# A change to a kernel

A Trainium2 kernel in Tile. Each change is traced through the code before it is run; then its result is given, and at the end why.

## The inputs

From the reference program:

~~~python
D_MODEL = 1024
BATCH = 1
SEQ = 2048
DEPTH = 1
N_MIXERS = 3
N_RWKV = (DEPTH + 2) // N_MIXERS
N_RET = (DEPTH + 1) // N_MIXERS
N_MOBA = DEPTH // N_MIXERS
RWKV_HEAD = 64
RWKV_HEADS = D_MODEL // RWKV_HEAD
RWKV_DECAY_LORA = 64
RWKV_AAA_LORA = 64
RWKV_GATE_LORA = 160
RWKV_GN_EPS = 64e-5
RET_HEADS = 4
RET_QK_DIM = D_MODEL // RET_HEADS
RET_V_DIM = 2 * D_MODEL // RET_HEADS
RET_CHUNK = 128
RET_ROPE_BASE = 10000.0
RET_GN_EPS = 1e-5
MOBA_HEADS = 16
MOBA_HEAD_DIM = D_MODEL // MOBA_HEADS
MOBA_BLOCK = 256
MOBA_TOPK = 3
MOBA_Q_CHUNK = 16
FFN_DIM = 2816
CONV_WIDTH = 3
LN_EPS = 1e-5
DEEPNORM_ALPHA = (2 * DEPTH) ** 0.25
DEEPNORM_BETA = (8 * DEPTH) ** -0.25
kernel_name = 'hybrid_rwkv7_retnet_moba_convffn'
~~~

The reference program's inputs, by name, type and shape:

~~~text
x: float32 [1, 2048, 1024]
rwkv_mix: float32 [1, 6, 1024]
rwkv_w_rkv: float32 [1, 3, 1024, 1024]
rwkv_w0: float32 [1, 1024]
rwkv_w1: float32 [1, 1024, 64]
rwkv_w2: float32 [1, 64, 1024]
rwkv_a0: float32 [1, 1024]
rwkv_a1: float32 [1, 1024, 64]
rwkv_a2: float32 [1, 64, 1024]
rwkv_g1: float32 [1, 1024, 160]
rwkv_g2: float32 [1, 160, 1024]
rwkv_k_k: float32 [1, 1024]
rwkv_k_a: float32 [1, 1024]
rwkv_r_k: float32 [1, 16, 64]
rwkv_gn_g: float32 [1, 1024]
rwkv_gn_b: float32 [1, 1024]
rwkv_w_o: float32 [1, 1024, 1024]
ret_w_in: float32 [0, 1024, 6144]
ret_gn_g: float32 [0, 2048]
ret_gn_b: float32 [0, 2048]
ret_w_o: float32 [0, 2048, 1024]
moba_w_qkv: float32 [0, 1024, 3072]
moba_w_o: float32 [0, 1024, 1024]
ffn_w_in: float32 [1, 1024, 5632]
ffn_conv_w: float32 [1, 3, 5632]
ffn_conv_b: float32 [1, 5632]
ffn_w_out: float32 [1, 2816, 1024]
ln1_g: float32 [1, 1024]
ln1_b: float32 [1, 1024]
ln2_g: float32 [1, 1024]
ln2_b: float32 [1, 1024]
~~~

## The kernel

This version passes the check below. Parts that the changes do not touch are left out, as marked.

~~~python
import heapq
import math
from collections import deque
from contextlib import ExitStack
import numpy as np
import concourse.bass as bass
import concourse.tile as tile
from concourse import mybir
F32 = mybir.dt.float32
F32R = mybir.dt.float32r
I32 = mybir.dt.int32
AF = mybir.ActivationFunctionType
OP = mybir.AluOpType
PSUM = bass.MemoryType.PSUM
DRAM = bass.MemoryType.DRAM
T, D, FF = 2048, 1024, 2816
NT = T // 128
KD = D // 128
# ... lines 19 to 27 left out
class Plan:
    def __init__(self, slots, fifo=False):
        self.free = dict(slots)
        self.fifo = fifo
        self.nodes = []
    def add(self, eng, dur, prio, fn, deps=(), take=(), give=(), lat=None):
        n = Node()
        n.eng, n.dur, n.prio, n.fn = eng, dur, prio, fn
        n.lat = {"PE": 0.2, "ACT": 0.25, "DVE": 0.13, "SP": 2.3}[eng] if lat is None else lat
        n.take, n.give = take, give
        n.deps = [d for d in deps if d is not None]
        n.outs, n.left, n.start = [], len(n.deps), None
        for d in n.deps:
            d.outs.append(n)
        self.nodes.append(n)
        return n
# ... lines 44 to 73 left out
                        out.append(n)
                        cnt += 1
                        heapq.heappush(ev, (now + n.dur, cnt, "e", n))
                        cnt += 1
                        heapq.heappush(ev, (now + n.dur + n.lat, cnt, "d", n))
                        break
                    skipped.append(x)
                for x in skipped:
                    heapq.heappush(q, x)
            if not ev:
                raise RuntimeError(f"no group can start: {self.free}")
            now = ev[0][0]
            while ev and ev[0][0] <= now + 1e-9:
                _, _, kind, n = heapq.heappop(ev)
                if kind == "d":
                    for s in n.give:
                        self.free[s] += 1
                    for m in n.outs:
                        m.left -= 1
                        if not m.left:
                            heapq.heappush(ready.setdefault(m.eng, []), (m.prio, idx[id(m)], m))
        self.span = now
        return out
class K:
    def __init__(self, tc, a, dbg=None):
        self.tc, self.nc, self.a, self.dbg = tc, tc.nc, a, dbg
        self.plan_only = False
    def ld(self, out, in_):
        return self.nc.sync.dma_start(out, in_)
    st = ld
    def mv(self, out, in_):
        return self.nc.gpsimd.dma_start(out, in_)
    def split(self, H, L, x):
        self.nc.scalar.activation(H, x, AF.Copy)
        self.nc.vector.tensor_tensor(L, x, H, op=OP.subtract)
    def mm3(self, ps, lH, lL, rH, rL, start, stop):
        nc = self.nc
        nc.tensor.matmul(ps, lH, rH, start=start, stop=False)
        nc.tensor.matmul(ps, lH, rL, start=False, stop=False)
# ... lines 113 to 123 stand in the diff
            nc.vector.scalar_tensor_tensor(out if i == 2 else y, w, 1.5, y, op0=OP.add, op1=OP.mult)
    def run(self, phases="ASWF", scratch=None):
        tc, nc, a = self.tc, self.nc, self.a
        with ExitStack() as ctx:
            dram = ctx.enter_context(tc.tile_pool(name="dram", bufs=1, space=DRAM))
            self.S = {}
            mk = scratch or (lambda shape, name: dram.tile(shape, F32, name=name))
            for t in range(NT):
                for q in ("vc", "vg", "gnbg", "Y"):
                    self.S[q, t] = mk([128, D], f"{q}_{t}")
                self.S["gs", t] = mk([128, 2, D], f"gs_{t}")
                for h in range(2):
                    s = mk([129, 5, 512], f"in_{t}_{h}")
                    self.S["in", t, h] = s[1:129]
                    for i, q in enumerate(("r", "kp", "kkn", "b", "th")):
                        self.S[q, t, h] = s[0:128, i] if q == "kkn" else s[1:129, i]
                    self.S["kk0", t, h] = s[128:129, 2]
                    c = slice(h * 512, h * 512 + 512)
                    for q in ("vc", "vg", "gnbg", "Y"):
                        self.S[q, t, h] = self.S[q, t][:, c]
                    self.S["gateg", t, h] = self.S["gs", t][:, 0, c]
                    self.S["svbg", t, h] = self.S["gs", t][:, 1, c]
            self.x1T = [dram.tile([128, KD, 512], F32, name=f"x1T_{b}") for b in range(T // 512)]
            self.xn1 = [dram.tile([128, D], F32, name=f"xn1_{t}") for t in range(NT)]
            self.NU = [dram.tile([64, 1024], F32, name=f"NU_{t}") for t in range(NT)]
            self.XD = [dram.tile([64, 1024], F32, name=f"XD_{t}") for t in range(NT)]
            top = ctx.enter_context(tc.tile_pool(name="top", bufs=1))
            self.ident = top.tile([128, 128], F32, name="ident")
            self.ld(self.ident, a["c_ident"])
            if "A" in phases:
                self.phase_a()
            if "S" in phases:
                self.phase_s()
            if "W" in phases:
# ... lines 158 to 165 stand in the diff
            E = lambda **kw: ctx.enter_context(tc.tile_pool(**kw))
            o = self.TA
            sl = o["slots"]
            cst = E(name="a_cst", bufs=1)
            wp = E(name="a_w", bufs=1)
            xp = E(name="a_x", bufs=sl["xT"])
            xh = E(name="a_xh", bufs=sl["xh"])
            wk = E(name="a_wk", bufs=2)
            sm = E(name="a_sm", bufs=2)
            pg = E(name="a_pg", bufs=sl["pg"], space=PSUM)
            ph = E(name="a_ph", bufs=sl["ph"], space=PSUM)
            plp = E(name="a_pl", bufs=sl["pl"], space=PSUM)
            TT = nc.vector.tensor_tensor
            STT = nc.vector.scalar_tensor_tensor
            CP = lambda out, in_, **kw: nc.scalar.activation(out, in_, AF.Copy, **kw)
            v8 = lambda ap: ap.rearrange("p (h i) -> p h i", i=64)
            bc8 = lambda ap: ap.unsqueeze(2).to_broadcast([128, 8, 64])
            ctx.enter_context(tc.manual_schedule())
            W = lambda tag: wk.tile([128, 512], F32, name=tag, tag=tag, bufs=sl[tag])
            pl = self.plan_a = Plan({**sl, **{f"W{h}{k}": 1 for h in range(2) for k in range(KD)}}, fifo=True)
            mb = lambda n: n * 4 / 2 ** 20
            def dma(prio, n, fn, deps=(), **kw):
                return pl.add("SP", max(0.5, 2.6 * mb(n)), prio, fn, deps, lat=2.2, **kw)
            mix = cst.tile([128, 6, KD], F32, name="mix")
            mix1 = cst.tile([128, 6, KD], F32, name="mix1")
            hid2s = [cst.tile([128, 256], F32R, name=f"hid2_{i}") for i in range(2)]
            junk = cst.tile([128, 64], F32, name="junk")
            def f_mix():
                self.ld(mix, a["mixT"])
            def f_init():
                nc.vector.tensor_scalar(mix1, mix, -1.0, 1.0, op0=OP.mult, op1=OP.add)
            def f_ones():
                ones = wk.tile([128, 256], F32, name="ones", tag="z", bufs=1)
                nc.vector.memset(ones, 1.0)
                for h2 in hid2s:
                    nc.vector.tensor_copy(h2[64:128], ones[64:128])
            n_mix = pl.add("DVE", 0.1, -100, f_init, [dma(-100, 6 * KD * 128, f_mix)])
            n_ones = pl.add("DVE", 0.7, -40, f_ones)
            C = {}
            prev = {}
            for sw, (q, wi, mm, ml) in enumerate((("k", 1, 2, 4), ("v", 2, 3, 5), ("r", 0, 0, 1))):
                base = sw * NT // 2 * o["g"]
                wt = base + o["wt"]
                M1 = 224 if q == "v" else 128
                l1 = a[{"k": "a1d", "v": "g1d", "r": "w1d"}[q]]
                def staged(prio, n, src, shape, tag="stg", **kw):
# ... lines 212 to 215 left out
                    return ref, dma(prio, n, fn, take=("stg",) + kw.get("take", ()))
                def two(prio, ref, n_ld, d, fH, fL, deps=()):
                    n1 = pl.add("ACT", 0.52 * d, prio, fH, [n_ld] + list(deps))
                    return pl.add("DVE", 0.6 * d, prio, fL, [n1], give=("stg",))
                l1n = []
                for k2 in range(KD // 2):
                    ref, n = staged(wt + 0.1 * k2 - 10, 256 * M1, l1[:, 2 * k2:2 * k2 + 2], [128, 2, M1],
                                    take=("l1",) if k2 == 0 else ())
                    def fH(ref=ref, k2=k2, sw=sw, M1=M1):
                        if k2 == 0:
                            for x in "HL":
                                C["l1" + x, sw] = cst.tile([128, KD, 224], F32R, name=f"l1{x}", tag=f"l1{x}")
                        CP(C["l1H", sw][:, 2 * k2:2 * k2 + 2, 0:M1], ref["t"])
# ... lines 229 to 231 left out
                    l1n.append(two(wt + 0.1 * k2 - 10, ref, n, M1 / 256, fH, fL, l1n[-1:]))
                wn = {}
                def weights(h):
                    for k in range(KD):
                        pr = wt + 0.1 * k + 10 * h
                        ref, n = staged(pr, 128 * 512, a["w_rkv"][wi, k * 128:(k + 1) * 128, h * 512:(h + 1) * 512],
                                        [128, 512], take=(f"W{h}{k}",))
                        def fH(ref=ref, h=h, k=k, sw=sw):
                            for x in "HL":
                                C[x, h, k, sw] = wp.tile([128, 512], F32R, name=f"W{x}{h}{k}")
                            CP(C["H", h, k, sw], ref["t"])
# ... lines 243 to 247 left out
                for h in range(2):
                    c = slice(h * 512, h * 512 + 512)
                    pr = wt + 5 + 10 * h
                    def alloc2(sw=sw):
                        C["l2", sw] = [cst.tile([128, D], F32R, name=f"l2{x}", tag=f"l2{x}") for x in "ABC"]
                    if q == "v":
                        ref, n = staged(pr, 128 * 512, a["g2"][0:128, c], [128, 512], take=() if h else ("l2",))
                        def fH(ref=ref, h=h, c=c, sw=sw, alloc2=alloc2):
                            if h == 0:
                                alloc2()
                            CP(C["l2", sw][0][:, c], ref["t"])
                        def fL(ref=ref, c=c, sw=sw):
                            TT(C["l2", sw][1][:, c], ref["t"], C["l2", sw][0][:, c], op=OP.subtract)
                        l2n.append(two(pr, ref, n, 1, fH, fL, l2n[-1:]))
                        ref, n = staged(pr + 0.1, 96 * 512, a["g2r"][:, c], [96, 512])
                        def fH(ref=ref, c=c, sw=sw):
                            CP(C["l2", sw][2][0:96, c], ref["t"])
                        def fL(ref=ref, c=c, sw=sw):
                            g = C["l2", sw][2]
                            TT(g[64:96, c], ref["t"][64:96], g[64:96, c], op=OP.subtract)
                        l2n.append(two(pr + 0.1, ref, n, 1, fH, fL, l2n[-1:]))
                    else:
                        nm = "a2" if q == "k" else "w2"
                        ref, n = staged(pr, 128 * 512, a[nm + "d"][:, c], [128, 512], take=() if h else ("l2",))
                        def fA(ref=ref, h=h, c=c, sw=sw, alloc2=alloc2):
                            if h == 0:
                                alloc2()
                            CP(C["l2", sw][0][:, c], ref["t"])
                        nA = pl.add("ACT", 0.52, pr, fA, [n] + l2n[-1:], give=("stg",))
                        ref, n = staged(pr + 0.1, 128 * 512, a[nm + "s"][:, c], [128, 512])
                        def fz(ref=ref):
                            ref["z"] = wk.tile([128, 512], F32R, name="l2z", tag="z", bufs=1)
                            CP(ref["z"], ref["t"])
                        def fB(ref=ref, c=c, sw=sw):
                            TT(C["l2", sw][1][:, c], ref["t"], ref["z"], op=OP.subtract)
                        def fb(ref=ref, c=c, sw=sw):
                            CP(C["l2", sw][1][64:65, c], ref["t"][64:65])
                        n1 = pl.add("ACT", 0.52, pr + 0.1, fz, [n, nA, n_ones], take=("z",))
                        n2 = pl.add("DVE", 0.6, pr + 0.1, fB, [n1], give=("z",))
                        l2n.append(pl.add("ACT", 0.4, pr + 0.1, fb, [n2], give=("stg",)))
                weights(1)
                rows = {"k": ("k_k", "k_a"), "v": ("gn_g", "gn_b"), "r": ("r_k",)}[q]
                def f_rows(sw=sw, rows=rows):
                    for i, nm in enumerate(rows):
                        C[nm] = cst.tile([128, D], F32, name=f"row_{nm}", tag=f"row{i}")
                        self.ld(C[nm], bc_rows(a[nm]))
                n_row = dma(wt + 8, 2 * 128 * D, f_rows, take=("row",))
                users = []
                G = T // 256
                for g in range(G):
                    gb = base + g * o["g"]
                    last = g == G - 1
                    X = {}
                    def f_x(X=X, g=g):
                        X["xT"] = xT = xp.tile([128, KD, 257], F32, name="xT")
                        if g == 0:
                            nc.gpsimd.memset(xT[:, :, 0:1], 0.0)
                            self.ld(xT[:, :, 1:257], a["xT"][:, :, 0:256])
                        else:
                            self.ld(xT, a["xT"][:, :, g * 256 - 1:g * 256 + 256])
                    n_x = dma(gb + o["ml"] + o["ldp"], 128 * KD * 257, f_x, take=("xT",))
                    def prep(tag, mi, pr, fin=(), X=X, n_x=n_x):
                        out = []
                        for u in range(4):
                            def f_t(u=u):
                                x = X[tag, u] = xp.tile([128, 2, 256], F32, name="xi", bufs=sl["xi"])
                                for j in range(2):
                                    k = u * 2 + j
                                    CP(x[:, j], X["xT"][:, k, 1:257], scale=mix1[:, mi, k:k + 1])
                            def f_xi(u=u):
                                x = X[tag, u]
                                for j in range(2):
                                    k = u * 2 + j
                                    STT(x[:, j], X["xT"][:, k, 0:256], mix[:, mi, k:k + 1], x[:, j],
                                        op0=OP.mult, op1=OP.add)
                            def f_H(u=u):
                                H = xh.tile([128, 2, 256], F32R, name="xiH")
                                L = xh.tile([128, 2, 256], F32R, name="xiL")
                                X[tag + "s", u] = (H, L)
                                CP(H, X[tag, u])
                            def f_L(u=u):
                                H, L = X[tag + "s", u]
                                TT(L, X[tag, u], H, op=OP.subtract)
                            p = pr + 0.2 * u
                            n1 = pl.add("ACT", 0.64, p, f_t, [n_x, n_mix] + out[-1:] * (u > 2), take=("xi",))
                            n2 = pl.add("DVE", 0.72, p, f_xi, [n1], give=fin if u == 3 else ())
                            n3 = pl.add("ACT", 0.52, p, f_H, [n2], take=("xh",))
                            out.append(pl.add("DVE", 0.6, p, f_L, [n3], give=("xi",)))
                        return out
                    pn = prep("l", ml, gb + o["ml"])
                    def f_l1(X=X, sw=sw, q=q):
                        hp = X["hp"] = ph.tile([128, 256], F32, name="hp")
                        lH, lL = C["l1H", sw], C["l1L", sw]
                        for k in range(KD):
                            H, L = X["ls", k // 2]
                            self.mm3(hp, lH[:, k, 0:128], lL[:, k, 0:128], H[:, k % 2], L[:, k % 2], k == 0, k == KD - 1)
                        if q == "v":
                            hr = X["hr"] = ph.tile([128, 256], F32, name="hr")
                            for k in range(KD):
                                H, L = X["ls", k // 2]
                                self.mm3(hr[0:96], lH[:, k, 128:224], lL[:, k, 128:224], H[:, k % 2], L[:, k % 2],
                                         k == 0, k == KD - 1)
                    lp = gb + o["l1"]
                    n_l1 = pl.add("PE", 5.2 if q == "v" else 2.6, lp, f_l1, pn + l1n, take=("ph",),
# ... lines 352 to 360 stand in the diff
                            CP(X["gH"], X["sg"])
                            CP(X["gR"], X["sr"])
                        def f_gl(X=X):
                            TT(X["gL"], X["sg"], X["gH"], op=OP.subtract)
                            TT(X["gR"][32:64], X["sr"][32:64], X["gR"][32:64], op=OP.subtract)
                        n_h = pl.add("ACT", 1.2, lp, f_sg, [n_l1], take=("hid",), give=("ph",))
                        n_hid = [pl.add("DVE", 0.65, lp, f_gl, [n_h])]
                    else:
# ... lines 369 to 375 stand in the diff
                            CP(X["hid"], hs)
                            X["h2"] = hid2s[g % 2]
                            CP(X["h2"][0:64], hs[0:64])
                        def f_hl(X=X):
                            TT(X["hid"][64:128], X["hs"][64:128], X["hid"][64:128], op=OP.subtract)
                        n_h = pl.add("ACT", 0.9, lp, f_hid, [n_l1, n_ones], take=("hid",), give=("ph",) if q == "r" else ())
                        n_hid = [n_h, pl.add("DVE", 0.35, lp, f_hl, [n_h], give=("ph",) if q == "k" else ())]
                    pn = prep("m", mm, gb + o["mm"], ("xT",))
                    for h in range(2):
                        c = slice(h * 512, h * 512 + 512)
                        hn, st = [], {}
                        for tl in range(2):
                            t = g * 2 + tl
                            ts = slice(tl * 128, tl * 128 + 128)
                            pr = gb + 5.6 * (2 * h + tl)
                            po = pr + 5.6 + o["post"]
                            Z = {}
                            rows_end = bool(last and h and tl)
                            def f_mm(X=X, Z=Z, ts=ts, sw=sw, h=h):
                                ps = Z["ps"] = pg.tile([128, 512], F32, name="ps")
                                for k in range(KD):
                                    H, L = X["ms", k // 2]
                                    self.mm3(ps, H[:, k % 2, ts], L[:, k % 2, ts], C["H", h, k, sw], C["L", h, k, sw],
                                             k == 0, k == KD - 1)
                            n_mm = pl.add("PE", 5.14, pr, f_mm, pn + [wn[h, k] for k in range(KD)], take=("pg",),
                                          give=(("xh",) * 4 if h and tl else ()) +
                                          (tuple(f"W{h}{k}" for k in range(KD)) if last and tl else ()))
                            def f_l2(X=X, Z=Z, ts=ts, sw=sw, c=c, q=q):
                                p2 = Z["p2"] = plp.tile([128, 512], F32, name="p2")
                                w = C["l2", sw]
                                if q == "v":
                                    nc.tensor.matmul(p2, X["gH"][:, ts], w[0][:, c], start=True, stop=False)
                                    nc.tensor.matmul(p2, X["gL"][:, ts], w[0][:, c], start=False, stop=False)
                                    nc.tensor.matmul(p2, X["gH"][:, ts], w[1][:, c], start=False, stop=False)
                                    nc.tensor.matmul(p2, X["gR"][:, ts], w[2][0:96, c], start=False, stop=True)
                                else:
                                    nc.tensor.matmul(p2, X["hid"][:, ts], w[0][:, c], start=True, stop=False)
                                    nc.tensor.matmul(p2, X["h2"][:, ts], w[1][:, c], start=False, stop=True)
                            n_l2 = pl.add("PE", 0.86 if q == "v" else 0.43, pr + 0.1, f_l2, n_hid + l2n, take=("pl",),
                                          give=(("hid",) if h and tl else ()) + (("l2",) if last and h and tl else ()))
                            def store(nm, src, deps, give, prio, t=t, h=h, extra=None):
                                def fn():
                                    s = src()
                                    self.st(self.S[nm, t, h], s)
                                    if extra:
                                        self.st(self.S[extra, t, h], s[0:1])
                                return dma(prio, 128 * 512, fn, deps, give=give)
                            if q == "k":
                                def f_av(Z=Z):
                                    Z["av"] = W("av")
                                    nc.scalar.activation(Z["av"], Z["p2"], AF.Sigmoid)
                                def f_w(Z=Z, c=c):
                                    Z["w"] = W("w")
                                    STT(Z["w"], Z["av"], -1.0, C["k_a"][:, c], op0=OP.add, op1=OP.mult)
                                def f_kp(Z=Z):
                                    Z["kp"] = W("kp")
                                    STT(Z["kp"], Z["w"], 1.0, Z["ps"], op0=OP.add, op1=OP.mult)
                                def f_kr(Z=Z, c=c):
                                    Z["kr"] = W("kr")
                                    TT(Z["kr"], Z["ps"], C["k_k"][:, c], op=OP.mult)
                                def f_ss(Z=Z, st=st, tl=tl):
                                    if tl == 0:
                                        st["ss"] = sm.tile([128, 2, 8], F32, name="ss")
                                    for i in range(8):
                                        nc.scalar.activation(junk, Z["kr"][:, 64 * i:64 * i + 64], AF.Square,
                                                             accum_out=st["ss"][:, tl, i:i + 1])
                                n_av = pl.add("ACT", 0.48, po, f_av, [n_l2], take=("av",), give=("pl",))
                                n_w = pl.add("DVE", 0.6, po, f_w, [n_av, n_row], take=("w",))
                                n_kr = pl.add("DVE", 0.6, po, f_kr, [n_mm, n_row], take=("kr",))
                                n_kp = pl.add("DVE", 0.6, po, f_kp, [n_w, n_mm, n_kr] + users * rows_end, take=("kp",),
                                              give=("w", "pg") + ("row",) * rows_end)
                                users += [n_kp] * last
                                store("kp", lambda Z=Z: Z["kp"], [n_kp], ("kp",), po + 1)
                                hn.append(pl.add("ACT", 1.95, po + 0.5, f_ss, [n_kr] + hn))
                                st[tl] = (Z, n_av, t, po, n_w, store)
# ... lines 451 to 462 stand in the diff
                                    TT(v8(Z["vc"]), v8(Z["v"]), bc8(Z["mu"]), op=OP.subtract)
                                def f_vg(Z=Z):
                                    Z["vg"] = W("w")
                                    TT(Z["vg"], Z["v"], Z["p2"], op=OP.mult)
                                def f_gg(Z=Z, c=c):
                                    Z["gg"] = W("kp")
                                    TT(Z["gg"], Z["p2"], C["gn_g"][:, c], op=OP.mult)
                                def f_gb(Z=Z, c=c):
                                    Z["gb"] = W("kr")
                                    TT(Z["gb"], Z["p2"], C["gn_b"][:, c], op=OP.mult)
                                n_v = pl.add("ACT", 1.95, po, f_v, [n_mm], take=("av",), give=("pg",))
                                n_gg = pl.add("DVE", 0.6, po, f_gg, [n_l2, n_row], take=("kp",))
                                n_gb = pl.add("DVE", 0.6, po, f_gb, [n_l2, n_row, n_gg] + users * rows_end, take=("kr",),
                                              give=("row",) * rows_end)
                                users += [n_gb] * last
                                n_vg = pl.add("DVE", 0.6, po, f_vg, [n_v, n_gb], take=("w",), give=("pl",))
                                n_vc = pl.add("DVE", 0.8, po, f_vc, [n_v, n_vg], take=("kr",), give=("av",))
                                store("gateg", lambda Z=Z: Z["gg"], [n_gg], ("kp",), po + 1)
                                store("gnbg", lambda Z=Z: Z["gb"], [n_gb], ("kr",), po + 1)
                                store("vg", lambda Z=Z: Z["vg"], [n_vg], ("w",), po + 1)
                                store("vc", lambda Z=Z: Z["vc"], [n_vc], ("kr",), po + 1)
                            else:
                                def f_in(Z=Z, t=t, h=h):
                                    Z["kp"], Z["vg"], Z["gb"] = W("av"), W("kr"), W("av")
                                    self.ld(Z["kp"], self.S["kp", t, h])
                                    self.ld(Z["vg"], self.S["vg", t, h])
                                    self.ld(Z["gb"], self.S["gnbg", t, h])
                                def f_th(Z=Z):
                                    Z["th"] = W("w")
                                    nc.scalar.activation(Z["th"], Z["p2"], AF.Tanh, scale=0.5)
                                def f_r(Z=Z):
# ... lines 494 to 505 stand in the diff
                                    TT(Z["vg"], Z["vg"], Z["gb"], op=OP.add)
                                n_in = pl.add("SP", 1.9, pr - 6, f_in, take=("av", "kr", "av"), lat=2.3)
                                n_th = pl.add("ACT", 0.48, po, f_th, [n_l2], take=("w",), give=("pl",))
# ... lines 509 to 515 stand in the diff
                                store("r", lambda Z=Z: Z["r"], [n_r], ("kp",), po + 1)
                                store("svbg", lambda Z=Z: Z["vg"], [n_o2], ("kr",), po + 1)
                        if q == "k":
                            def f_rn(st=st):
                                s2 = st["ss"].rearrange("p a b -> p (a b)")
                                nc.vector.tensor_scalar(s2, s2, 1e-24, None, op0=OP.max)
                                st["rn"] = sm.tile([128, 2, 8], F32, name="rn")
                                self.rsqrt(sm, st["rn"].rearrange("p a b -> p (a b)"), s2, 16)
                            n_rn = pl.add("DVE", 1.55, st[1][3] + 1, f_rn, hn)
                            for tl in range(2):
                                Z, n_av, t, po, n_w, store = st[tl]
                                def f_kn(Z=Z, st=st, tl=tl):
                                    TT(v8(Z["kr"]), v8(Z["kr"]), bc8(st["rn"][:, tl]), op=OP.mult)
                                def f_bb(Z=Z):
                                    TT(Z["av"], Z["kr"], Z["av"], op=OP.mult)
                                n_kn = pl.add("DVE", 0.6, po + 2, f_kn, [n_rn])
                                n_bb = pl.add("DVE", 0.6, po + 2.1, f_bb, [n_kn, n_av, n_w])
                                s1 = store("kkn", lambda Z=Z: Z["kr"], [n_bb], ("kr",), po + 3, extra="kk0")
                                store("b", lambda Z=Z: Z["av"], [n_bb], ("av",), po + 3)
            if self.plan_only:
                return pl.order()
            for n in pl.order():
                n.fn()
    TS = dict(T=24.4, lds=-4.3, hs=4.7, inv=24.6, mrg=70.2, uv=0.0, st=54.9, cs=18.0,
              slots=dict(lds=2, pw=4, P=2, Pi=2, Pe=2, AR=3, BKn=3, Gm=3, PC=3, BKT=2, NUs=2, XU=2, XT=2, X11=1, mp=1,
                         FT=1, UV=2, pc=3, Yt=2))
    def phase_s(self):
        tc, nc, a = self.tc, self.nc, self.a
        with ExitStack() as ctx:
            E = lambda **kw: ctx.enter_context(tc.tile_pool(**kw))
            cst = E(name="s_cst", bufs=1)
            ldp = E(name="s_ld", bufs=2)
            wk = E(name="s_wk", bufs=2)
            ch3 = E(name="s_ch3", bufs=3)
            ch2 = E(name="s_ch2", bufs=2)
            sm = E(name="s_sm", bufs=2)
            pw = E(name="s_pw", bufs=4, space=PSUM)
            pm = E(name="s_pm", bufs=1, space=PSUM)
            pc = E(name="s_pc", bufs=3, space=PSUM)
            TT = nc.vector.tensor_tensor
            CP = lambda out, in_, **kw: nc.scalar.activation(out, in_, AF.Copy, **kw)
            MM = lambda out, l, r, **kw: nc.tensor.matmul(out, l, r, **{**dict(start=True, stop=True), **kw},
# ... lines 558 to 582 left out
            st = {"S0": sm.tile([128, 8, 64], F32, name="state")}
            nc.vector.memset(st["S0"], 0.0)
            V = {}
            o = self.TS
            pl = self.plan = Plan(o["slots"])
# ... lines 588 to 591 left out
            for t in range(NT):
                v = V[t] = {}
                b = t * o["T"]
                P = lambda off, b=b: b + off
                grams, pcs, ars = [], [], {}
                for h in range(2):
                    hb = b + h * o["hs"]
                    first = ("AR", "BKn", "Gm", "PC") if h == 0 else ()
                    def f_load(t=t, h=h):
                        l = tile_of(t, f"l{h}", ldp, [128, 5, 512], tag="lds")
                        self.ld(l, self.S["in", t, h])
                    n_l = pl.add("SP", 0.5, hb + o["lds"], f_load, take=("lds",), lat=5.2)
                    def f_cs(t=t, h=h, tri=None, nm=None):
                        ps = tile_of(t, (nm, h), pw, [128, 512], tag="pw")
                        MM(ps, tri, V[t][f"l{h}"][:, 4])
# ... lines 607 to 616 left out
                    def f_alloc(t=t):
# ... lines 618 to 620 left out
                        tile_of(t, "PC", sm, [128, 8, 2], bufs=3)
# ... lines 622 to 629 left out
                    n_M = pl.add("DVE", 0.6, hb + 0.5, f_M, [n_Pe], take=first, give=("Pe",))
                    if h == 0:
                        n_alloc = n_M
                    n_R = pl.add("DVE", 0.6, hb + 0.6, f_R, [n_P])
# ... lines 634 to 638 left out
                    def f_pc(t=t, h=h):
                        CP(V[t]["PC"][:, 4 * h:4 * h + 4], V[t]["pcp", h])
# ... lines 641 to 643 left out
                    for i, n_x in ((0, n_M), (1, n_R)):
                        def f_tr(t=t, h=h, i=i):
                            l = V[t][f"l{h}"]
                            ps = tile_of(t, ("tr", h, i), pw, [128, 4, 2, 64], tag="pw")
                            for p in range(4):
                                nc.tensor.transpose(ps[:, p].rearrange("q c t -> q (c t)"),
                                                    l[:, 2 - 2 * i, p * 128:(p + 1) * 128], self.ident)
                        def f_ar(t=t, h=h, i=i):
                            ps, AR = V[t]["tr", h, i], V[t]["AR"][:, :, 4 * h:4 * h + 4, i]
                            if i:
                                CP(AR.rearrange("q c p t -> q p c t"), ps)
                            else:
                                f = ps.rearrange("q p c t -> q p (c t)")
                                CP(AR[:, 0, :, 1:64], f[:, :, 0:63], scale=-1.0)
                                CP(AR[:, 1], f[:, :, 63:127], scale=-1.0)
                                CP(AR[:, 0, :, 0:1], f[:, :, 127:128], scale=-1.0)
# ... lines 660 to 664 left out
                    for c in range(2):
                        for part in range(2):
# ... lines 667 to 674 left out
                            n_bks.append(pl.add("DVE", 0.67, hb + 1.1 + c, f_bk, [n_Pi, n_alloc, n_R, n_M] +
                                                (n_bks + trs if last else []), give=("Pi", "lds") if last else ()))
                        def f_tb(t=t, h=h, c=c):
                            ps = tile_of(t, ("tb", h, c), pw, [128, 4, 128], tag="pw")
                            for p in range(4):
                                hd = 8 * h + 2 * p
                                nc.tensor.transpose(ps[:, p], V[t]["BKn"][:, c, hd:hd + 2].rearrange("q e i -> q (e i)"),
                                                    self.ident)
                        def f_bt(t=t, h=h, c=c):
                            x = V[t]["BKT", h, c] = BKTs[st_bkt[0] % 2]
                            st_bkt[0] += 1
                            for e in range(2):
                                CP(x[e][es(e)], V[t]["tb", h, c][es(e)])
# ... lines 688 to 690 left out
                        for e in range(2):
# ... lines 692 to 701 left out
                            grams.append(pl.add("DVE", 0.74, hb + 2.3 + c + 0.1 * e, f_gm, [n_g], give=("pw",)))
# ... lines 703 to 713 left out
                def f_xu(t=t):
                    x = tile_of(t, "XU", ch2, [128, 16, 32])
                    CP(x.rearrange("q m t -> q (m t)"), xui)
# ... lines 717 to 720 left out
                for s in range(31):
                    m, n = s // 2 + 1, 31 - s
                    def f_mul(t=t, s=s, m=m, n=n):
                        tmp = sm.tile([128, 144], F32, name="itmp")
# ... lines 725 to 731 left out
                    n1 = pl.add("DVE", d, ib + 0.5 * s, f_mul, prev)
                    prev = [pl.add("DVE", d, ib + 0.5 * s + 0.2, f_add, [n1], give=("NUs",) if s == 30 else ())]
# ... lines 734 to 736 left out
                def f_xt(t=t):
                    XT = V[t]["XT"] = XTs[t % 2]
# ... lines 739 to 756 left out
                def f_ft(t=t):
                    FT = tile_of(t, "FT", wk, [128, 2, 8, 32], bufs=1)
                    for e in range(2):
                        r = 64 * e + 32
                        CP(FT[r:r + 32], V[t]["mp1"][r:r + 32])
# ... lines 762 to 769 left out
                def f_x12(t=t):
                    for e in range(2):
                        r = 64 * e
                        CP(V[t]["XT"][r:r + 32, :, :, 32:64], V[t]["mp2"][r:r + 32])
                def f_ga(t=t):
                    for e in range(2):
                        CP(V[t]["Gm"][es(e), e, :, :, 0:64], V[t]["AR"][es(e), :, :, 0])
                mb = b + o["mrg"]
                n_x11 = pl.add("DVE", 0.6, mb, f_x11, [n_xt], take=("X11",))
# ... lines 779 to 790 left out
                for c in range(2):
                    sb = b + o["st"] + c * o["cs"]
                    def f_s0(t=t, c=c):
                        for e in range(2):
                            CP(eo(V[t]["UV"][:, c])[es(e), :, e], st["S0"][es(e)])
                    def f_z(t=t, c=c):
                        Z = tile_of(t, "Z", pc, [128, 8, 64], tag="pc")
# ... lines 798 to 800 left out
                    def f_zs(t=t):
                        x = tile_of(t, "Zs", wk, [128, 8, 64])
                        CP(x, V[t]["Z"])
# ... lines 804 to 808 left out
                    def f_su(t=t, c=c):
                        for e in range(2):
                            CP(eo(V[t]["UV"][:, c])[es(e), :, e], V[t]["SA"][es(e)])
# ... lines 812 to 821 left out
                    def f_w(t=t, c=c):
                        x = tile_of(t, "stmp", sm, [128, 8, 64], bufs=1)
                        TT(x, V[t]["dS"], st["S0"], op=OP.add)
                    def f_s1(t=t, c=c):
                        st["S0"] = sm.tile([128, 8, 64], F32, name="state")
# ... lines 827 to 832 left out
                    def f_yt(t=t, c=c):
                        if c == 0:
                            tile_of(t, "Yt", ch2, [128, 16, 64])
                        for e in range(2):
                            CP(eo(V[t]["Yt"])[es(c), :, e], V[t][f"Y{c}"][es(e)])
                    pre = prevS or []
                    n_s0 = pl.add("ACT", 1.04, sb, f_s0, pre + [n_uv])
                    n_z = pl.add("PE", 1.27, sb, f_z, [n_s0, n_ga], take=("pc",))
                    n_zs = pl.add("ACT", 0.48, sb, f_zs, [n_z], give=("pc",))
                    n_sa = pl.add("PE", 1.27, sb, f_sa, [n_zs, n_x12], take=("pc",), give=("XT",) if c else ())
                    n_su = pl.add("ACT", 0.96, sb, f_su, [n_sa], give=("pc",))
                    n_ds = pl.add("PE", 1.27, sb, f_ds, [n_su], take=("pc",))
                    n_y1 = pl.add("PE", 1.27, sb + 4, f_y1, pre + evs + ars[0], take=("pc",))
                    n_w = pl.add("DVE", 0.74, sb, f_w, [n_ds], give=("pc",))
                    n_s1 = pl.add("DVE", 0.6, sb, f_s1, [n_w, n_y1, n_s0] + pcs)
                    n_y2 = pl.add("PE", 1.27, sb + 4.5, f_y2, [n_su, n_y1], give=("AR", "BKn", "Gm", "PC", "UV") if c else ())
                    n_yt = pl.add("ACT", 0.96, sb + 5, f_yt, [n_y2], take=() if c else ("Yt",), give=("pc",))
# ... lines 850 to 857 left out
                pl.add("SP", 0.5, sb + 6, f_st, [n_yt], give=("Yt",), lat=3.0)
# ... lines 859 to 862 left out
    def ln(self, sm, out, x):
        nc = self.nc
        st = sm.tile([128, 2, 6], F32, name="bst")
        for h in range(2):
            nc.vector.bn_stats(st[:, h], x[:, h * 512:(h + 1) * 512])
        mv = sm.tile([128, 2], F32, name="bmv")
        nc.vector.bn_aggr(mv, st)
        ve = sm.tile([128, 1], F32, name="bve")
        nc.vector.tensor_scalar(ve, mv[:, 1:2], LN_EPS, None, op0=OP.add)
        rs = sm.tile([128, 1], F32, name="brs")
        self.rsqrt(sm, rs, ve, 1)
        nc.vector.tensor_scalar(out, x, mv[:, 0:1], rs, op0=OP.subtract, op1=OP.mult)
    def phase_w(self):
        tc, nc, a = self.tc, self.nc, self.a
        with ExitStack() as ctx:
            E = lambda **kw: ctx.enter_context(tc.tile_pool(**kw))
            cst = E(name="w_cst", bufs=1)
            wk = E(name="w_wk", bufs=2)
            sm = E(name="w_sm", bufs=2)
# ... lines 882 to 887 left out
            X = {}
# ... lines 889 to 896 left out
            def head_norm(t):
# ... lines 898 to 900 left out
                ss = sm.tile([128, 16], F32, name="ss")
                nc.vector.tensor_reduce(ss, v16(sq), mybir.AxisListType.X, OP.add)
                nc.vector.tensor_scalar(ss, ss, 1.0 / 64, GN_EPS, op0=OP.mult, op1=OP.add)
                rn = sm.tile([128, 16], F32, name="rn")
                self.rsqrt(sm, rn, ss, 16)
# ... lines 906 to 908 left out
            def transpose(t, src):
                ps = []
                for u in range(2):
                    ps.append(pw.tile([128, 4, 128], F32, name="tr"))
                    for j in range(4):
                        k = u * 4 + j
                        nc.tensor.transpose(ps[u][:, j], src[:, k * 128:(k + 1) * 128], self.ident)
                return ps
            def y_split(t):
# ... lines 918 to 920 left out
                for u, ps in enumerate(transpose(t, x["yg"])):
                    self.split(yH[:, u * 4:u * 4 + 4], yL[:, u * 4:u * 4 + 4], ps)
# ... lines 923 to 929 left out
            def norm(t):
                x = X[t]
                x["xn"] = wk.tile([128, D], F32, name="xn")
                self.ln(sm, x["xn"], x["xt"])
                self.st(self.xn1[t], x["xn"])
            def out(t):
                xT = wk.tile([128, KD, 128], F32, name="x1Ts")
                for u, ps in enumerate(transpose(t, X[t]["xn"])):
                    for j in range(4):
                        k = u * 4 + j
                        nc.scalar.activation(xT[:, k], ps[:, j], AF.Identity, bias=gb[:, 1, k:k + 1],
                                             scale=gb[:, 0, k:k + 1])
                self.st(self.x1T[t // 4][:, :, (t % 4) * 128:(t % 4) * 128 + 128], xT)
# ... lines 943 to 966 left out
    def phase_f(self):
        tc, nc, a = self.tc, self.nc, self.a
        with ExitStack() as ctx:
            E = lambda **kw: ctx.enter_context(tc.tile_pool(**kw))
# ... lines 971 to 976 left out
            sm = E(name="f_sm", bufs=2)
            pu = E(name="f_pu", bufs=4, space=PSUM)
            po = E(name="f_po", bufs=4, space=PSUM)
# ... lines 980 to 987 left out
            for dst, nm in ((ag, "ln1_g"), (ab, "ln1_b")):
                self.ld(dst, bc_rows(a[nm]))
                nc.scalar.activation(dst, dst, AF.Copy, scale=ALPHA)
            car = cst.tile([128, 2 * NF, 2], F32, name="car")
            nc.vector.memset(car, 0.0)
            for B in range(T // 512):
# ... lines 994 to 1000 left out
                acc = [po.tile([128, 512], F32, name="acc") for _ in range(4)]
                As, xrs = [], []
                def wout(f, h):
# ... lines 1004 to 1007 left out
                    for tl in range(4):
                        ts = slice(tl * 128, tl * 128 + 128)
                        self.mm3(acc[tl], As[f][0][:, ts], As[f][1][:, ts], H, L, f == 0, f == NF - 1)
                for f in range(NF):
                    cv = []
                    for j, fc in enumerate((f, NF + f)):
# ... lines 1014 to 1017 left out
                        ps = pu.tile([128, 512], F32, name="ps")
                        for k in range(KD):
                            self.mm3(ps, H[:, k], L[:, k], xs[k][0], xs[k][1], k == 0, k == KD - 1)
                        hb = wk.tile([128, 514], F32, name="hb")
                        nc.gpsimd.tensor_copy(hb[:, 0:2], car[:, fc])
                        nc.scalar.activation(hb[:, 2:514], ps, AF.Copy)
                        c = wk.tile([128, 512], F32, name=f"cv{j}")
                        nc.scalar.activation(c, ps, AF.Identity, bias=cw[:, fc, 3:4], scale=cw[:, fc, 2:3])
# ... lines 1026 to 1043 left out
                for h in range(2):
                    c = slice(h * 512, h * 512 + 512)
                    if h:
                        acc = [po.tile([128, 512], F32, name="acc") for _ in range(4)]
                        for f in range(NF):
                            wout(f, 1)
                    for tl in range(4):
                        TT(xrs[tl][:, c], xrs[tl][:, c], acc[tl], op=OP.add)
                for tl in range(4):
                    x = xrs[tl]
                    self.ln(sm, x, x)
# ... lines 1055 to 1057 left out
def layouts(i):
# ... lines 1059 to 1062 left out
    o["xT"] = c(x.T.reshape(KD, 128, T).transpose(1, 0, 2))
    o["mixT"] = c(i["rwkv_mix"][0].reshape(6, KD, 128).transpose(2, 0, 1))
    o["w_rkv"] = c(i["rwkv_w_rkv"][0])
    kp = lambda w: w.reshape(KD, 128, -1).transpose(1, 0, 2)
    for n, w in (("w1d", "rwkv_w1"), ("a1d", "rwkv_a1")):
        w = kp(i[w][0])
        o[n] = c(np.concatenate([w, w], -1))
    w = kp(i["rwkv_g1"][0])
# ... lines 1071 to 1087 left out
    same = (n[:, None] // 64) == (n[None, :] // 64)
# ... lines 1089 to 1120 left out
~~~

## The check

Each version is built for the chip and then run in the instruction-level simulator with its race detector on. The run must end, and the outputs must be finite and agree with the reference within bounds. A version can fail by a data race, a semaphore race, a deadlock, NaN or inf, wrong values, a read of memory that it has not written, or a refusal by the build. The simulator fills memory that was never written with NaN and refuses most reads of bytes that still belong to an earlier tile. Tile gives a tile its slot at its first write; tiles of one tag take their slots in the order in which the code first writes them, while other ready work may be reordered; a deadlock over slots is found when the kernel is built.

## Change 1, to the kernel above

~~~diff
--- before.py
+++ after.py
@@ -113,11 +113,11 @@
         nc.tensor.matmul(ps, lL, rH, start=False, stop=stop)
     def rsqrt(self, pool, out, x, n):
         nc = self.nc
-        t = pool.tile([128, n], I32, name=f"rsi{n}")
+        t = pool.tile([128, n], I32, name=f"rsi{n}", bufs=1)
         nc.vector.tensor_scalar(t, x.bitcast(I32), 1, None, op0=OP.arith_shift_right)
-        y = pool.tile([128, n], F32, name=f"rsy{n}")
+        y = pool.tile([128, n], F32, name=f"rsy{n}", bufs=1)
         nc.vector.tensor_scalar(y.bitcast(I32), t, -1.0, float(0x5F3759DF), op0=OP.mult, op1=OP.add)
-        w = pool.tile([128, n], F32, name=f"rsw{n}")
+        w = pool.tile([128, n], F32, name=f"rsw{n}", bufs=1)
         for i in range(3):
             nc.vector.tensor_tensor(w, y, y, op=OP.mult)
             nc.vector.scalar_tensor_tensor(w, w, -0.5, x, op0=OP.mult, op1=OP.mult)
@@ -158,8 +158,8 @@
                 self.phase_w()
             if "F" in phases:
                 self.phase_f()
-    TA = dict(g=26.0, ml=-16.0, l1=-7.0, mm=-8.0, post=1.0, wt=-30.0, ldp=-6.0,
-              slots=dict(stg=3, z=1, xT=2, xi=3, xh=10, pg=4, pl=2, ph=1, hid=2, av=4, kr=4, w=2, kp=2, l1=1, l2=1, row=1))
+    TA = dict(g=20.0, ml=-22.1, l1=-8.2, mm=-19.7, post=6.2, wt=-20.0, ldp=0.0,
+              slots=dict(stg=3, z=1, xT=2, xi=3, xh=11, pg=4, pl=2, ph=1, hid=2, av=4, kr=4, w=2, kp=2, l1=1, l2=1, row=1))
     def phase_a(self):
         tc, nc, a = self.tc, self.nc, self.a
         with ExitStack() as ctx:
@@ -352,9 +352,9 @@
                                   give=("xh",) * 4 + (("l1",) if last else ()))
                     if q == "v":
                         def f_sg(X=X):
-                            X["sg"] = sm.tile([128, 256], F32, name="sg")
+                            X["sg"] = sm.tile([128, 256], F32, name="sg", bufs=1)
                             nc.scalar.activation(X["sg"], X["hp"], AF.Sigmoid)
-                            X["sr"] = sm.tile([96, 256], F32, name="sr")
+                            X["sr"] = sm.tile([96, 256], F32, name="sr", bufs=1)
                             nc.scalar.activation(X["sr"], X["hr"][0:96], AF.Sigmoid)
                             X["gH"], X["gR"] = sm.tile([128, 256], F32R, name="gH"), sm.tile([96, 256], F32R, name="gR")
                             X["gL"] = sm.tile([128, 256], F32R, name="gL")
@@ -369,7 +369,7 @@
                         def f_hid(X=X, g=g, q=q):
                             hs = X["hp"]
                             if q == "r":
-                                hs = sm.tile([128, 256], F32, name="sg")
+                                hs = sm.tile([128, 256], F32, name="sg", bufs=1)
                                 nc.scalar.activation(hs, X["hp"], AF.Tanh)
                             X["hs"] = hs
                             X["hid"] = sm.tile([128, 256], F32R, name="gH")
@@ -451,12 +451,10 @@
                             elif q == "v":
                                 def f_v(Z=Z):
                                     Z["v"] = W("av")
-                                    Z["mu"] = sm.tile([128, 8], F32, name="mu")
+                                    Z["mu"] = sm.tile([128, 8], F32, name="mu", bufs=4)
                                     for i in range(8):
                                         s = slice(64 * i, 64 * i + 64)
-                                        CPa(Z["v"][:, s], Z["ps"][:, s], Z["mu"][:, i:i + 1])
-                                def CPa(out, in_, acc):
-                                    nc.scalar.activation(out, in_, AF.Copy, accum_out=acc)
+                                        CP(Z["v"][:, s], Z["ps"][:, s], accum_out=Z["mu"][:, i:i + 1])
                                 def f_vc(Z=Z):
                                     Z["vc"] = W("kr")
                                     nc.vector.tensor_scalar(Z["mu"], Z["mu"], 1.0 / 64, None, op0=OP.mult)
@@ -494,12 +492,13 @@
                                     Z["r"] = W("kp")
                                     CP(Z["r"], Z["ps"])
                                 def f_w1(Z=Z, c=c):
-                                    Z["sb"] = sm.tile([128, 8], F32, name="mu")
+                                    Z["sb"] = sm.tile([128, 8], F32, name="mu", bufs=4)
                                     TT(Z["kp"], Z["kp"], C["r_k"][:, c], op=OP.mult)
                                 def f_w2(Z=Z):
                                     TT(Z["kp"], Z["kp"], Z["ps"], op=OP.mult)
                                 def f_sb(Z=Z):
-                                    nc.vector.tensor_reduce(Z["sb"], v8(Z["kp"]), mybir.AxisListType.X, OP.add)
+                                    for i in range(8):
+                                        CP(junk, Z["kp"][:, 64 * i:64 * i + 64], accum_out=Z["sb"][:, i:i + 1])
                                 def f_o1(Z=Z):
                                     TT(v8(Z["vg"]), v8(Z["vg"]), bc8(Z["sb"]), op=OP.mult)
                                 def f_o2(Z=Z):
@@ -509,7 +508,7 @@
                                 n_r = pl.add("ACT", 0.48, po, f_r, [n_mm], take=("kp",))
                                 n_w1 = pl.add("DVE", 0.6, po, f_w1, [n_in, n_row])
                                 n_w2 = pl.add("DVE", 0.6, po, f_w2, [n_w1, n_mm, n_r], give=("pg",))
-                                n_sb = pl.add("DVE", 0.6, po, f_sb, [n_w2])
+                                n_sb = pl.add("ACT", 1.95, po, f_sb, [n_w2])
                                 n_o1 = pl.add("DVE", 0.6, po, f_o1, [n_sb], give=("av",))
                                 n_o2 = pl.add("DVE", 0.6, po, f_o2, [n_o1], give=("av",))
                                 store("th", lambda Z=Z: Z["th"], [n_th], ("w",), po + 1)
~~~

### Trace

1. Hunks in order.
- `rsqrt`: tags `rsi{n}`, `rsy{n}`, `rsw{n}` get one slot each, in every caller's pool.
- `TA`: new offsets (`g=20`, `ml=-22.1`, `l1=-8.2`, `mm=-19.7`, `post=6.2`, `wt=-20`, `ldp=0`) and `xh=11` for tags `xiH` and `xiL`.
- `f_sg`, `f_hid`: `sg` and `sr` get one slot.
- `f_v`: `mu` gets four slots; `CPa` goes and `CP(..., accum_out=...)` replaces it.
- `f_w1`: `sb`, tag `mu`, four slots. `f_sb`: the vector reduce becomes eight ACT copies into `junk`, summing into `sb`.
- `n_sb`: engine ACT, 1.95.

2. Space in phase A, bytes per partition. `xh` grows by 2 tags x 2048 = 4096. Is there room?
- `ident` 512, `mix` and `mix1` 384, `hid2` 2048, `junk` 256: 3200.
- `l1H/L` 2 x 8 x 224 x 4 = 14336, so 17536. `l2A/B/C` 12288, so 29824. `row0/1` 8192, so 38016.
- `WH/WL`: 32 x 2048 = 65536, so 103552.
- `xT`: 2 x 8224 = 16448, so 120000. `xi` 6144, so 126144. `xh`: 22 x 2048 = 45056, so 171200.
- `stg` (allocation in lines left out; taken as 3 x 2048) 6144, `z` 2048: 179392. `av` 8192, `kr` 8192, `w` 4096, `kp` 4096: 203968.
- `sg` 1024, `sr` 1024, `gH/gR/gL` 6144: 212160. `ss` 128, `rn` 128, `mu` 4 x 32 = 128, three rsqrt tags 192: 212736.

The Trainium skill's SBUF page leaves about 208 KiB, or 212992, after the DMA scratch. The total fits by less than 256 bytes. Every size is a multiple of 32. The single slots of `sg`, `sr` and rsqrt are what make it fit. PSUM is unchanged: 4 + 2 + `hp` + `hr` = 8 banks.

3. `rsqrt` with one slot. `t` is last read by the op that writes `y`; `y` and `w` are last read by the op at `i == 2`, which writes `out`. Can call n+1 block call n? Call n needs only its own `x`, `t`, `y`, `w`, and `out` is a tile of another tag. The second call's first writes wait for the first call's last reads, and nothing in the first call waits on the second. All ops are on the vector engine. In phases W and F, where work may be reordered, the same one-way dependence holds, for n=1 and n=16 separately. No cycle forms.

4. `sg` and `sr` with one slot, while `hid` allows 2. The order is fixed by hand on each engine, and it is enough for this slot that `f_sg` of g+1 is emitted after `f_gl` of g. `f_gl(g)` becomes ready 0.25 after `n_h(g)` ends. `n_l1(g+1)` needs `ph`, given only when `n_h(g)` is done, and takes 5.2 on PE in sweep v and 2.6 in sweep r; `n_h(g+1)` follows that plus 0.2. Could DVE be busy past that? `n_hid(g)` has priority gb-8.2. Competing work: l preparation of g+1 at gb-2.1 to gb-1.5, later. Posts of g-1: gb-20+5.6+6.2 = gb-8.2 for j=0, then gb-2.6, gb+3, gb+8.6. Only one tile's posts tie with it, and m preparation of g at gb-19.7 should mostly be over; moreover `n_l1(g+1)` needs `f_L` at gb-1.5, which stands behind `n_hid(g)` on the same DVE heap once that is ready.

Might l(g+1) be ready beforehand? `xh` is 11: l(g) 4, m(g) 4, and 3 remain, so its fourth piece usually needs slots from `n_l1(g)`. Then `n_h(g)` at gb-8.2 beats `f_H` at gb-1.5 on ACT. Group 0 of r follows v's last group under the same `ph` token. The order holds by priority and timing, though not by an explicit edge.

5. `mu` in sweep v. First write is the ACT accumulator in `f_v`; last use is `f_vc`. `n_v` takes `av` and `n_vc` gives it, so at most 4 `mu` are live. Four slots match four `av` tokens; a fifth `f_v` comes only after an `f_vc` was emitted. In sweep r, `n_in` takes two `av` each, and the first is given back after `n_o1`, the last reader of `sb`. At most two are live. At the v to r turn the same `av` count covers both. This closes.

6. `f_sb` on ACT. `CP` passes `**kw`, so `accum_out` reaches the activation. Input `Z["kp"]` is SBUF F32, written by `f_w2`, and `n_sb` depends on `n_w2`. `junk` is [128, 64], the slice is 64 wide, and nobody reads `junk`. Each `sb` column i is written for i=0..7 before `f_o1` reads all eight on DVE, with the edge `[n_sb]` and Tile's dependency on the tile. The scalar page says that the accumulator output sums the fp32 results along the free dim, so the value equals the former reduce up to rounding. `f_ss` writes `junk` on the same engine, tracked as a tile. `kp` was allocated under `av`, given at `n_o1`, after `f_sb`.

7. `CPa` removed: its printed uses were in `f_v` only. `CP` is defined at the top of the phase. Now `ps` is read in v by ACT alone; in r, `n_w2` still follows `n_r`, and Tile keeps same-bank accesses of two engines apart.

8. DRAM order with new offsets. `f_in` has no deps. Sweep bases are 0, 160 and 320. `f_in` for t=0 has priority 314; v's stores for t=0 are near 160+11.8+1 = 172.8. A middle tile keeps nearly the same gap. Emission before the store would need slots taken far ahead of priority; the `fifo` code is among the lines left out and is unchanged.

9. Slots at the v to r turn, the tightest place. v's last posts stand at 311.8, 317.4, 323, 328.6; `n_in` of r at 314, 319.6, 325.2. Suppose two `n_in` hold all four `av`. They wait for r's `row`, given by v's last `n_gb`. Does that need `av`? Its list is `n_l2, n_row, n_gg, users` and `kr`. `kr`: 2 held by r, 2 left for the `n_gb` of the last two tiles. `pl`: two, also for those tiles. So `row` is given. r's `n_mm` needs `pg`: v's two plus two of r = 4. `n_r` takes `kp`, freed by stores. `n_o1` and `n_o2` return `av`, then v's `n_v` at 323 proceeds. `n_th` waits for `pl`, but `n_o1` does not need it. A stall, not a cycle.

10. `xh=11` is odd against groups of 4. l(g+1) pieces at gb-2.1 to gb-1.5 precede m(g+1) at gb+0.3, and `n_l1` or the last `n_mm` returns four each. Holding 8 plus 3 partial leaves the earlier holders complete, so they finish and release.

11. Weighing. No certain fault appears. The riskiest new access is the write of the lone `sg` slot by the next group; it is covered by the `ph` token, given by `n_h`, and by the priority of `n_hid`. Next come the few bytes left in SBUF and the turn of step 9. The forecast is that the build fits, the order completes, and values agree.

Verdict before the run: it passes the check (chance of passing: 77 in 100).

### Result

The version passed the check.

## Why change 1 passed

A near version deadlocked:

~~~text
DeadlockException: Deadlock detected!
Tile mu_3757 (needed by I-3758, InstActivation from kernel.py::180) is waiting for a slot of tag 'mu' (without tag= or offset=, a tile's tag is its name) of pool 'a_sm' (bufs=2); all of that tag's slots are held by mu_3697, mu_3738.
Tile p2_3860 (needed by I-3861, InstMatmult from kernel.py::407) is waiting for a slot of tag 'p2' (without tag= or offset=, a tile's tag is its name) of pool 'a_pl' (bufs=2); all of that tag's slots are held by p2_3772, p2_3791.
If the tiles on a line above must be live at the same time, raise bufs= for their tag or give some of them another tag.
  line 1116, in kernel: with _tile.TileContext(nc) as tc:
~~~

From that version to this one:

~~~diff
--- before.py
+++ after.py
@@ -452,5 +452,5 @@
                                 def f_v(Z=Z):
                                     Z["v"] = W("av")
-                                    Z["mu"] = sm.tile([128, 8], F32, name="mu")
+                                    Z["mu"] = sm.tile([128, 8], F32, name="mu", bufs=4)
                                     for i in range(8):
                                         s = slice(64 * i, 64 * i + 64)
@@ -493,5 +493,5 @@
                                     CP(Z["r"], Z["ps"])
                                 def f_w1(Z=Z, c=c):
-                                    Z["sb"] = sm.tile([128, 8], F32, name="mu")
+                                    Z["sb"] = sm.tile([128, 8], F32, name="mu", bufs=4)
                                     TT(Z["kp"], Z["kp"], C["r_k"][:, c], op=OP.mult)
                                 def f_w2(Z=Z):
~~~

The weakest place was the `mu` slots in sweep v. `f_v` first writes a `mu` tile on ACT and its last reader is `f_vc` on DVE. The plan hands out `av` (4) at `n_v` and takes it back only at `n_vc`, so up to four `mu` may be live in the emitted order, and the plan has no `mu` token. `bufs=4` in `Z["mu"] = sm.tile(...)` matches that count. In sweep r each `n_in` takes two `av`, so at most two `sb` are live.

The near version differs only in the two `mu` allocations. With `bufs=2` an activation needs a third `mu` while two are held. The waiting `p2` matmul is, by the line in the message, the first one of the `q == "v"` branch, which puts the stall in sweep v. Its slots come back after `f_vg`, and `mu` after `f_vc`, both on DVE. Likely a DVE instruction ahead of these needs ACT work queued behind the blocked `f_v`; the message does not name it.

The deciding rule comes from code and message: slots of a tag must cover the tiles that the hand-made order keeps live, where the instruction that frees a slot needs work queued behind the blocked write. The build finds the cycle, so the near version reaches no chip.

The trace in hindsight. The forecast was right. Step 5 decided it: four `av` tokens bound live `mu` tiles at four, equal to `bufs=4`. Step 11 ranked the single `sg` slot as riskiest, whereas the near version broke on `mu`. The sum of step 2 recounts to 212736 bytes, within about 208 KiB, but its `stg` term rests on a left-out allocation. Step 4 rests on priorities and estimated durations, with no explicit edge, and steps 8 and 9 lean on a scheduler partly left out. The pass settles for this build that the pools fit and that `sg`, the v to r turn and `xh=11` make no slot cycle. It settles nothing about timing on a chip.

To carry over. When a hand-made order is retimed, count for each tag with no token of its own how many tiles the tokens around it allow to be live, and compare with `bufs`. Here `av=4` allowed four `mu`, and in this retimed order two slots deadlocked and four passed.
